# A change to a kernel

A Trainium2 kernel in raw Bass. Each change is traced through the code before it is run; then its result is given, and at the end why.

## The inputs

From the reference program:

~~~python
D_MODEL = 1024
BATCH = 1
SEQ = 256
DEPTH = 2
GRID_W = 64
CTX_LEN = 256
N_MOD = 9
RET_HEADS = 4
RET_DK = 256
RET_DV = 512
RET_CHUNK = 128
ATT_HEADS = 8
ATT_KV_HEADS = 2
ATT_HD = 128
Q_BLOCK = 128
FFN_DIM = 2816
ROPE_THETA = 10000.0
EPS = 1e-6
N_RET = (DEPTH + 1) // 2
N_ATT = DEPTH // 2
ADA_SCALE = 0.5
kernel_name = "hybrid_retention_gqa_macaron_dit"
F32 = jnp.float32
_drawn_inputs = setup_inputs
def setup_inputs(seed: int = 0) -> dict:
    key = jax.random.key(seed)
    ks = jax.random.split(key, 20)
    D = D_MODEL
    nrm = lambda k, shp, fan: jax.random.normal(k, shp, F32) * fan ** -0.5
    ret_in = RET_HEADS * (2 * RET_DK + 2 * RET_DV)
    att_in = (ATT_HEADS + 2 * ATT_KV_HEADS) * ATT_HD
    base = jnp.log(-jnp.log1p(-(2.0 ** (-5.0 - jnp.arange(RET_HEADS, dtype=F32)))))
    return {
        "x": jax.random.normal(ks[0], (BATCH, SEQ, D), F32),
        "c": jax.random.normal(ks[1], (BATCH, D), F32),
        "ctx": jax.random.normal(ks[2], (BATCH, CTX_LEN, D), F32),
        "c_ctx": jax.random.normal(ks[3], (D,), F32),
        "ada_w": nrm(ks[4], (DEPTH, D, N_MOD * D), D) * ADA_SCALE,
        "ada_b": 0.01 * jax.random.normal(ks[5], (DEPTH, N_MOD * D), F32),
        "norm_g": 1.0 + 0.02 * jax.random.normal(ks[6], (DEPTH, 3, D), F32),
        "ffn_w1": nrm(ks[7], (DEPTH, 2, D, 2 * FFN_DIM), D),
        "ffn_w2": nrm(ks[8], (DEPTH, 2, FFN_DIM, D), FFN_DIM),
        "ret_w_in": nrm(ks[9], (N_RET, D, ret_in), D),
        "ret_w_out": nrm(ks[10], (N_RET, RET_HEADS * RET_DV, D), RET_HEADS * RET_DV),
        "ret_decay_f": base[None] + 0.01 * jax.random.normal(ks[11], (N_RET, RET_HEADS), F32),
        "ret_decay_b": base[None] + 0.01 * jax.random.normal(ks[12], (N_RET, RET_HEADS), F32),
        "att_w_qkv": nrm(ks[13], (N_ATT, D, att_in), D),
        "att_w_o": nrm(ks[14], (N_ATT, ATT_HEADS * ATT_HD, D), ATT_HEADS * ATT_HD),
        "att_q_gain": 1.0 + 0.02 * jax.random.normal(ks[15], (N_ATT, ATT_HD), F32),
        "att_k_gain": 1.0 + 0.02 * jax.random.normal(ks[16], (N_ATT, ATT_HD), F32),
        "final_g": 1.0 + 0.02 * jax.random.normal(ks[17], (D,), F32),
    }
def setup_inputs(seed=0):
    import zlib
    import numpy as np
    out = dict(_drawn_inputs(seed))
    spreads = {}
    factors = {'ada_b': 4.237, 'norm_g': 5.705, 'att_q_gain': 8.0, 'att_k_gain': 8.0, 'final_g': 2.869}
    for name, (base, spread) in spreads.items():
        noise = np.random.default_rng([zlib.crc32(name.encode()), seed]).standard_normal(out[name].shape)
        drawn = base * np.exp(spread * noise) if base else spread * noise
        out[name] = __import__('jax').numpy.asarray(drawn.astype(out[name].dtype))
    for name, factor in factors.items():
        out[name] = (out[name] * factor).astype(out[name].dtype)
    return out
~~~

## The kernel

This version passes the check below. Parts that the changes do not touch are left out, as marked.

~~~python
from contextlib import ExitStack
import concourse.bass as bass
from concourse import mybir
F32 = mybir.dt.float32
F32R = mybir.dt.float32r
ALU = mybir.AluOpType
ACT = mybir.ActivationFunctionType
AX_X = mybir.AxisListType.X
P = 128
D = 1024
KD = D // P
LAT = 256
CTX = 256
N = LAT + CTX
DEPTH = 2
NMOD = 9
FFN = 2816
EPS = 1e-6
RH, RDK, RDV = 4, 256, 512
AH, AKV, AHD = 8, 2, 128
UNIT = 2048
HALVES = (12, 10)
ADA = 256
ADA_L = NMOD * D // ADA
ADA_PRO = 8
BAND = 384
UNITS_FFN = sum(HALVES) + 2 * KD
UNITS_RET_HEAD = 8
U_FFN = {(0, 0): 0}
U_RET = UNITS_FFN
U_FFN[(0, 1)] = U_RET + RH * UNITS_RET_HEAD
U_FFN[(1, 0)] = U_FFN[(0, 1)] + UNITS_FFN
U_GQA = U_FFN[(1, 0)] + UNITS_FFN
U_FFN[(1, 1)] = U_GQA + 10
U_END = U_FFN[(1, 1)] + UNITS_FFN
G_FFN = {(0, 0): 0, (0, 1): 22, (1, 0): 44, (1, 1): 66}
ROW_NG, ROW_FG, ROW_C, ROW_CX, ROW_QG, ROW_KG, ROWS = 144, 192, 200, 208, 216, 217, 218
C_ID, C_ONE, C_D, C_RC, C_RS, C_AC, C_AS, C_END = 0, 128, 256, 640, 896, 1152, 1408, 1664
CH_Q, CH_K, CH_V, CH_S = 4, 6, 8, 12
CH_GV, CH_GQ, CH_GO, CH_GP = 2, 4, 8, 12
S_NORM = {(0, 0): 0, (0, 1): 1, (0, 2): 6, (1, 0): 7, (1, 1): 8, (1, 2): 15}
S_RET, S_GQA, S_FIN = 2, 9, 16
ADA_RUNS = [(0, 12), (20, 30), (32, 38), (U_FFN[(0, 1)], U_FFN[(0, 1)] + 12),
            (U_FFN[(0, 1)] + 20, U_FFN[(0, 1)] + 30), (U_FFN[(1, 0)], U_FFN[(1, 0)] + 12),
            (U_FFN[(1, 0)] + 20, U_FFN[(1, 0)] + 22)]
def unit_sizes():
    runs = []
    for key in sorted(U_FFN):
        u = U_FFN[key]
        for rows in HALVES:
            runs += [(u, rows, UNIT), (u + rows, KD, rows * P)]
            u += rows + KD
        if key == (0, 0):
            runs.append((U_RET, RH * UNITS_RET_HEAD, UNIT))
        if key == (1, 0):
            runs.append((U_GQA, 10, UNIT))
    return runs
def ada_slice(u):
    a = ADA_PRO
    for first, end in ADA_RUNS:
        if first <= u < end:
            return a + u - first
        a += end - first
    return None
assert sum(end - first for first, end in ADA_RUNS) + ADA_PRO == DEPTH * ADA_L
def bodies(u, count, lag=0):
    at = [ada_slice(u + 2 * b - lag) for b in range(count)]
    runs, lo = [], 0
    for b in range(1, count + 1):
        if b == count or (at[b] is None) != (at[lo] is None) or (at[lo] is not None and at[b] - at[lo] != 2 * (b - lo)):
            runs.append((lo, b, None if at[lo] is None else at[lo] - 2 * lo))
            lo = b
    return runs
class Steps:
    def __init__(self, sem):
        self.sem, self.base, self.it, self.per, self.local = sem, 0, 0, 0, 0
    def enter(self, it, per):
        self.base += self.local
        self.it, self.per, self.local = it, per, 0
    def leave(self, count):
        assert self.local == self.per, (self.local, self.per)
        self.base, self.it, self.per, self.local = self.base + self.per * count, 0, 0, 0
    def mark(self, ins):
        ins.then_inc(self.sem, 1)
        self.local += 1
        return self.it * self.per + (self.base + self.local)
def build(nc, x, ctx, vecs, dec, consts, ada_w, units, out):
    stack = ExitStack()
    with stack:
        def sb(name, shape, dt=F32):
            return stack.enter_context(nc.sbuf_tensor(name, shape, dt))
        def sem(name):
            return stack.enter_context(nc.semaphore(name))
        xT = sb("xT", [P, KD, N])
        h_hi = sb("h_hi", [P, KD, N], F32R)
        h_lo = sb("h_lo", [P, KD, N], F32R)
        a_hi = sb("a_hi", [P, 15, N], F32R)
        a_lo = sb("a_lo", [P, 15, N], F32R)
        raw = sb("raw", [P, 2, UNIT])
        w_hi = sb("w_hi", [P, 2, UNIT], F32R)
        w_lo = sb("w_lo", [P, 2, UNIT], F32R)
        ada = sb("ada", [P, UNIT])
        acc = sb("acc", [P, 2, ADA])
        park = sb("park", [P, 8, N])
        tmp = sb("tmp", [P, 2, N])
        full = sb("full", [P, 2, N])
        ssum = sb("ssum", [P, N])
        sq = sb("sq", [P, N])
        diag = sb("diag", [P, N])
        cst = sb("cst", [P, C_END])
        band = sb("band", [P, 2, BAND])
        vecT = sb("vecT", [P, ROWS])
        modT = sb("modT", [P, DEPTH * NMOD * KD, 2])
        sT = sb("sT", [P, KD, 2])
        aff = sb("aff", [P, KD, 2])
        gate = sb("gate", [P, KD, 2])
        sd = sb("sd", [P, 4])
        rs = sb("rs", [P, 4])
        lg = sb("lg", [P, 2 * RH])
        dec_row = sb("dec_row", [1, 2 * RH])
        smx, snb, sden, sinv = (band[:, 0, 2 * AH * i:2 * AH * (i + 1)] for i in range(4))
        mark = sb("mark", [P, 1])
        job_diag = [diag, acc[:, :, :].rearrange("p c n -> p (c n)")]
        pair = stack.enter_context(nc.psum_tensor("pair", [P, 2, 2, N], F32))
        ps_s = stack.enter_context(nc.psum_tensor("ps_s", [P, N], F32))
        psx = stack.enter_context(nc.psum_tensor("psx", [P, 3, N], F32))
        ident = cst[:, C_ID:C_ID + P]
        ones = cst[:, C_ONE:C_ONE + P]
        diff = cst[:, C_D:C_D + BAND]
# ... lines 130 to 139 left out
        S = {n: sem(n) for n in names}
        raw_landed = [S["raw_landed0"], S["raw_landed1"]]
        ada_landed = [S["ada_landed0"], S["ada_landed1"]]
        pro_landed = [S[f"pro_landed{a}"] for a in range(ADA_PRO)]
        def f32(ap):
            return ap.bitcast(F32)
# ... lines 146 to 151 left out
        def _(sp):
            def load_unit(u, j, size, wait):
                if wait:
                    sp.wait_ge(S["lo_ready"], u - 1)
                sp.dma_start(raw[:, j:j + 1, 0:size], units[bass.ds(u, 1), :, 0:size].rearrange("u p n -> p u n")
                             ).then_inc(raw_landed[j], 16)
            def load_ada_half(a, half):
                cols = slice(half * UNIT // 2, (half + 1) * UNIT // 2)
                sp.dma_start(ada[:, cols].unsqueeze(1), ada_w[bass.ds(a, 1), :, cols].rearrange("u p n -> p u n")
                             ).then_inc(ada_landed[half], 16)
            def load_ada(a):
                if isinstance(a, int) and a == ADA_PRO:
                    sp.wait_ge(S["pro_mm"], 3)
                    load_ada_half(a, 0)
                else:
                    sp.wait_ge(S["acc_ready"], a - ADA_PRO)
                load_ada_half(a, 1)
                if not (isinstance(a, int) and a == DEPTH * ADA_L - 1):
                    sp.wait_ge(S["acc_half"], a - (ADA_PRO - 1))
                    load_ada_half(a + 1, 0)
            sp.dma_start(cst[:, :], consts).then_inc(S["consts_in"], 16)
# ... lines 173 to 175 left out
            def load_pro(a):
                sp.dma_start(pro_slot[a], ada_w[a]).then_inc(pro_landed[a], 16)
# ... lines 178 to 184 left out
            load_pro(6)
            def stream(u, count, size):
                def body(it, a0):
                    for j in range(2):
                        if isinstance(it, int) and u + it == 0:
                            if j == 0:
                                sp.wait_ge(S["pro_mm"], 2)
                            else:
                                sp.wait_ge(S["x_tr"], KD)
                                load_pro(3)
                                load_pro(7)
                                sp.wait_ge(S["pro_acc"], 3)
                            load_unit(j, j, size, False)
                        else:
                            load_unit(u + 2 * it + j, j, size, True)
                        if a0 is not None:
                            load_ada(a0 + 2 * it + j)
                for lo, hi, a0 in bodies(u, count // 2, lag=2):
                    if u + lo == 0 or (a0 is not None and a0 + 2 * lo == ADA_PRO):
                        body(lo, a0)
                        lo += 1
                    if hi == lo + 1:
                        body(lo, a0)
                    elif hi > lo:
                        with sp.Fori(lo, hi) as it:
                            body(it, a0)
            for u0, count, size in unit_sizes():
                stream(u0, count, size)
            outv = out.rearrange("(t p) d -> p t d", p=P)
            for t in range(2):
# ... lines 215 to 219 left out
        def _(pe):
            mm = nc.tensor.matmul
            def mm3(dst, whi, wlo, xhi, xlo, start, stop):
                mm(dst, wlo, xhi, start=start, stop=False)
                mm(dst, whi, xlo, start=False, stop=False)
                return mm(dst, whi, xhi, start=False, stop=stop)
            def wait_unit(u):
                if not isinstance(u, int) or u > 0:
                    pe.wait_ge(S["pair_free"], u + 1)
                pe.wait_ge(S["lo_ready"], u + 1)
            def rows_sum(src, s, tiles, bank=ps_s):
                for t in range(tiles):
                    last = mm(bank[:, 8 + t:9 + t], src[:, t * P:(t + 1) * P], ones[:, 0:1], start=True, stop=True)
                last.then_inc(S["st_sum"], 1)
            def rows_bcast(bank, s, width, src=None):
                pe.wait_ge(S["st_diag"], s + 1)
                mm(bank[:, 0:width], ones, (diag if src is None else src)[:, 0:width], start=True, stop=True).then_inc(S["st_bcast"], 1)
            def ada_mm(a):
                pe.wait_ge(S["acc_ready"], a - (ADA_PRO - 1))
                for c in range(2):
                    for cond in range(2):
                        last = mm(ps_s[:, 2 * c + cond:2 * c + cond + 1], acc[:, cond, c * P:(c + 1) * P],
                                  ones[:, 0:1], start=True, stop=True)
                last.then_inc(S["ada_mm"], 1)
            def unit_cols(u, j, width, h0, halfway=None):
# ... lines 245 to 248 left out
                for k in range(KD):
                    if k == KD // 2 and halfway is not None:
                        halfway()
                    pe.wait_ge(S["h_ready"], h0 + k + 1)
# ... lines 253 to 266 left out
            def unit_down(u, j, rows, width, u_gu):
                wait_unit(u)
                for r in range(rows):
                    pe.wait_ge(S["pair_free"], u_gu + r + 3)
                    last = mm3(pair[:, j, 0, 0:width], w_hi[:, j, r * P:(r + 1) * P], w_lo[:, j, r * P:(r + 1) * P],
                               a_hi[:, r, 0:width], a_lo[:, r, 0:width], r == 0, r == rows - 1)
                last.then_inc(S["pe_unit"], 1)
            def norm(n, u_prev, tiles, bank=1):
                pe.wait_ge(S["ss_ready"], NSS[n])
                rows_sum(ssum, n, tiles)
                rows_bcast(psx[:, bank], n, tiles * P)
            def ffn(l, f, width):
                u = U_FFN[(l, f)]
                h0 = H0[(l, 2 * f)]
                for half, rows in enumerate(HALVES):
                    for lo, hi, a0 in bodies(u, rows // 2):
                        with pe.Fori(lo, hi) as it:
                            for j in range(2):
                                unit_gu(u + 2 * it + j, j, width, h0)
                                if a0 is not None:
                                    ada_mm(a0 + 2 * it + j)
                    u_gu, u = u, u + rows
                    for lo, hi, a0 in bodies(u, KD // 2):
                        with pe.Fori(lo, hi) as it:
                            for j in range(2):
                                unit_down(u + 2 * it + j, j, rows, width, u_gu)
                                if a0 is not None:
                                    ada_mm(a0 + 2 * it + j)
                    u += KD
# ... lines 296 to 302 left out
            def x_transposes(d):
                xin = park[:, :, :].rearrange("p (t a) n -> p t (a n)", t=4)
                if d >= 4:
                    pe.wait_ge(S["x_up"], d - 3)
                for t in range(4):
                    last = nc.tensor.transpose(pair[:, (d % 4) // 2, d % 2, t * P:(t + 1) * P],
                                               xin[:, t, d * P:(d + 1) * P], ident)
                last.then_inc(S["x_tr"], 1)
            def pro_slice(a):
                pe.wait_ge(pro_landed[a], 16)
                w = pro_slot[a].rearrange("p (k c n) -> p k c n", k=KD, c=2)
                for c in range(2):
                    for k in range(KD):
                        last = mm(ps_s[:, 16 + 4 * a + 2 * c:18 + 4 * a + 2 * c], w[:, k, c], sT[:, k, :],
                                  start=k == 0, stop=k == KD - 1)
                last.then_inc(S["pro_mm"], 1)
# ... lines 319 to 325 left out
            def pro_rows(i):
                pe.wait_ge(S["pro_acc"], i + 1)
                for c in range(2):
                    for cond in range(2):
                        q = 16 + 4 * (4 + i) + 2 * c + cond
                        last = mm(ps_s[:, q:q + 1], pro_acc[i][:, cond, c * P:(c + 1) * P], ones[:, 0:1],
                                  start=True, stop=True)
                return last
# ... lines 334 to 340 left out
            ffn(0, 0, N)
            pe.wait_ge(S["mod_ready"], MODS_NORM[(0, 1)])
            norm(1, 0, 4)
            def retention(hd):
                U = U_RET + 8 * hd
# ... lines 346 to 381 left out
                for c in range(2):
                    for k in range(KD):
                        last = mm3(pair[:, 1, c], whi[:, k, c], wlo[:, k, c], h_hi[:, k], h_lo[:, k],
                                   k == 0, k == KD - 1)
                        if c == 1 and k == 2:
                            pe.wait_ge(S["o_copied"], 4 * hd + 4)
                            rows_bcast(psx[:, 1], S_RET + hd, N)
# ... lines 389 to 411 left out
            ffn(0, 1, N)
            pe.wait_ge(S["mod_ready"], MODS_NORM[(1, 0)])
            norm(S_NORM[(1, 0)], 0, 4)
            ffn(1, 0, N)
            pe.wait_ge(S["mod_ready"], MODS_NORM[(1, 1)])
            norm(S_NORM[(1, 1)], 0, 4)
            h0 = H0[(1, 1)]
            U = U_GQA
            def job_sum(job):
                pe.wait_ge(S["g_sq"], job + 1)
                pe.wait_ge(S["st_sqrt"], S_GQA + job)
                rows_sum(sq if job % 2 else ssum, S_GQA + job, 4)
            def job_bcast(job):
                if job >= 2:
                    pe.wait_ge(S["kn_norm"], job - 1)
                rows_bcast(psx[:, job % 2], S_GQA + job, N, job_diag[job % 2])
# ... lines 428 to 510 left out
        def _(act):
            fn = nc.scalar.activation
            def split_hi(base, it, off, mul=2, size=UNIT):
                slot = off % 2
                act.wait_ge(raw_landed[slot], it * (8 * mul) + 16 * ((base + off) // 2 + 1))
                v = it * mul + (base + off)
                if not isinstance(v, int) or v >= 2:
                    act.wait_ge(S["pe_unit"], v)
                fn(w_hi[:, slot, 0:size], raw[:, slot, 0:size], ACT.Copy).then_inc(S["hi_ready"], 1)
            def square_x(d, slot, ss, width, wait):
                if wait is not None:
                    act.wait_ge(S["pair_free"], wait)
                if not isinstance(ss, int) or ss or d >= 2:
                    act.wait_ge(S["ss_ready"], d + (ss - 1))
                fn(full[:, slot:slot + 1, 0:width], xT[:, bass.ds(d, 1), 0:width], ACT.Square).then_inc(S["x_sq"], 1)
            def norm(n, l, third, width, split=None, bank=ps_s):
                if split is not None:
                    split_hi(split - 1, 0, 1)
                act.wait_ge(S["st_sum"], n + 1)
                fn(sd[:, 0:width // P], bank[:, 8:8 + width // P], ACT.Sqrt, scale=1.0 / D, bias=EPS
                   ).then_inc(S["st_sqrt"], 1)
                if l is None:
                    return
                h0 = H0[(l, third)]
                q0 = (l * NMOD + 3 * third) * KD
                def affine(d):
                    act.wait_ge(S["t_ready"], h0 + d + 1)
                    if d >= 2:
                        act.wait_ge(S["h_ready"], h0 + d - 1)
                    for cond in range(width // 256):
                        cols = slice(cond * 256, (cond + 1) * 256)
                        last = fn(full[:, d % 2, cols], tmp[:, d % 2, cols], ACT.Identity,
                                  scale=aff[:, d, cond:cond + 1], bias=modT[:, q0 + d, cond:cond + 1])
                    last.then_inc(S["n_full"], 1)
                for d in range(KD):
                    affine(d)
                    act.wait_ge(S["n_full"], h0 + d + 1)
                    fn(h_hi[:, d, 0:width], full[:, d % 2, 0:width], ACT.Copy).then_inc(S["n_hi"], 1)
            def ffn(l, f, width):
                u = U_FFN[(l, f)]
                g = G_FFN[(l, f)]
                nc.scalar.preload_act_table(ACT.Silu)
                for half, rows in enumerate(HALVES):
                    with act.Fori(0, rows // 2) as it:
                        for j in range(2):
                            uu = u + 2 * it + j
                            gg = g + 2 * it + j
                            act.wait_ge(S["pe_unit"], uu + 2)
                            fn(tmp[:, j, 0:width], pair[:, j, 0, 0:width], ACT.Silu).then_inc(S["silu_ready"], 1)
                            act.wait_ge(S["u_ready"], gg + 1)
                            fn(a_hi[:, bass.ds(2 * it + j, 1), 0:width], full[:, j:j + 1, 0:width], ACT.Copy
                               ).then_inc(S["u_hi"], 1)
                            split_hi(u, it, j + 2)
                    u += rows
                    g += rows
                    last = (l, f, half) == (1, 1, 1)
                    def dbody(it, last_body=False):
                        for j in range(2):
                            if half and not (isinstance(it, int) and 2 * it + j == 0):
                                square_x(2 * it + (j - 1), (j + 1) % 2, SS0[(l, f)], width, u + 2 * it + (j + 2))
                            if half and last_body and j == 1:
                                square_x(KD - 1, 1, SS0[(l, f)], width, u + KD + 2)
                            elif not (last and last_body):
                                split_hi(u, it, j + 2, 2, UNIT if last_body else rows * P)
                    if half:
                        nc.scalar.preload_act_table(ACT.Sqrt)
                    dbody(0)
                    with act.Fori(1, KD // 2 - 1) as it:
                        dbody(it)
                    dbody(KD // 2 - 1, True)
                    u += KD
# ... lines 582 to 602 left out
            def retention(hd):
                U = U_RET + 8 * hd
# ... lines 605 to 657 left out
            ffn(0, 1, N)
            norm(S_NORM[(1, 0)], 1, 0, N, U_FFN[(1, 0)] + 1)
            ffn(1, 0, N)
            norm(S_NORM[(1, 1)], 1, 1, N, U_GQA + 1)
            U = U_GQA
            def job_square(job):
                if job >= 2:
                    act.wait_ge(S["st_sum"], S_GQA + job - 1)
                fn((sq if job % 2 else ssum)[:, :], park[:, job, :], ACT.Square).then_inc(S["g_sq"], 1)
            def root(job):
                act.wait_ge(S["st_sum"], S_GQA + job + 1)
                act.wait_ge(S["st_diag"], S_GQA + job)
                fn(sd[:, :], ps_s[:, 8:12], ACT.Sqrt, scale=1.0 / AHD, bias=EPS).then_inc(S["st_sqrt"], 1)
            def job_swap(job):
                w = (1 if job < 2 else 2) * LAT
                act.wait_ge(S["kn_norm"], job + 1)
                fn(tmp[0:P // 2, 0, 0:w], full[P // 2:P, job % 2, 0:w], ACT.Copy)
                fn(tmp[P // 2:P, 0, 0:w], full[0:P // 2, job % 2, 0:w], ACT.Copy).then_inc(S["kn_swap"], 1)
            def job_hi(job):
                act.wait_ge(S["kn_ready"], job + 1)
                fn(a_hi[:, job if job < 2 else CH_GQ + job - 2, :], full[:, job % 2, :], ACT.Copy
                   ).then_inc(S["kn_hi"], 1)
# ... lines 680 to 707 left out
            def probs(hh, qb):
                act.wait_ge(S["nb_ready"], hh + 1)
                n = 2 * hh + qb
                fn(park[:, 2 * (hh % 2) + qb, :], pair[:, hh % 2, qb], ACT.Exp, bias=snb[:, n:n + 1],
                   scale=AHD ** -0.5, accum_out=sden[:, n:n + 1]).then_inc(S["p_exp"], 1)
            def scale(hh):
                act.wait_ge(S["inv_ready"], hh + 1)
                for qb in range(2):
                    n = 2 * hh + qb
                    pb = park[:, 2 * (hh % 2) + qb, :]
                    fn(pb, pb, ACT.Copy, scale=sinv[:, n:n + 1]).then_inc(S["p_ready"], 1)
# ... lines 719 to 738 left out
            for i in range(4):
                if i < 3:
                    split_hi(U, 0, 8 + i)
                for d in (2 * i, 2 * i + 1):
                    square_x(d, d % 2, SS_GQA, LAT, U + 9 + i)
            norm(S_NORM[(1, 2)], 1, 2, LAT, U_FFN[(1, 1)] + 1)
            ffn(1, 1, LAT)
            norm(S_FIN, None, 0, LAT)
        @block.vector
        def _(dve):
            V = nc.vector
            step = Steps(S["dve_step"])
            def after(value):
                dve.wait_ge(S["dve_step"], value)
            def split_lo(v, slot, size=UNIT):
                dve.wait_ge(S["hi_ready"], v + 1)
                V.tensor_tensor(w_lo[:, slot, 0:size], raw[:, slot, 0:size], f32(w_hi[:, slot, 0:size]), ALU.subtract
                                ).then_inc(S["lo_ready"], 1)
            def ada_sum(a, half):
                w = ada[:, :].rearrange("p (k n) -> p k n", k=KD)
                dve.wait_ge(ada_landed[half], (a - (ADA_PRO - 1)) * 16)
                if half:
                    dve.wait_ge(S["acc_half"], a - (ADA_PRO - 1))
                ready = {}
                for k in range(half * KD // 2, (half + 1) * KD // 2):
                    for cond in range(2):
                        s = sT[:, k, cond:cond + 1]
                        if k == 0:
                            ins = V.tensor_scalar(acc[:, cond, :], w[:, k], s, None, ALU.mult)
                        else:
                            if k % (KD // 2):
                                after(ready[cond])
                            ins = V.scalar_tensor_tensor(out=acc[:, cond, :], in0=w[:, k], scalar=s,
                                                         in1=acc[:, cond, :], op0=ALU.mult, op1=ALU.add)
                        if (k + 1) % (KD // 2) == 0 and cond == 1:
                            ins.then_inc(S[("acc_half", "acc_ready")[half]], 1)
                        else:
                            ready[cond] = step.mark(ins)
            def ada_end(a):
                ada_out(a)
                if not (isinstance(a, int) and a == DEPTH * ADA_L - 1):
                    ada_sum(a + 1, 0)
            def ada_out(a):
                dve.wait_ge(S["ada_mm"], a - (ADA_PRO - 1))
                V.tensor_tensor(modT[:, bass.ds(2 * a, 2), :], ps_s[:, 0:4].rearrange("p (c o) -> p c o", o=2),
                                vecT[:, bass.ds(2 * a, 2)].unsqueeze(2).to_broadcast([P, 2, 2]), ALU.add
                                ).then_inc(S["mod_ready"], 1)
            ADA_STEPS = 2 * KD - 2
            def zero_sums():
                after(step.mark(V.memset(ssum[:, :], 0.0)))
            def add_square(d, slot, ss, width):
                dve.wait_ge(S["x_sq"], d + (ss + 1))
                if not isinstance(ss, int) or ss or d:
                    dve.wait_ge(S["ss_ready"], d + ss)
                V.tensor_tensor(ssum[:, 0:width], ssum[:, 0:width], full[:, slot, 0:width], ALU.add
                                ).then_inc(S["ss_ready"], 1)
            def norm_rstd(n, width, dst=diag):
                tiles = width // P
                dve.wait_ge(S["st_sqrt"], n + 1)
                r = step.mark(V.reciprocal(rs[:, 0:tiles], sd[:, 0:tiles]))
                after(r)
                for t in range(tiles):
                    last = V.tensor_scalar(dst[:, t * P:(t + 1) * P], ident, rs[:, t:t + 1], None, ALU.mult)
                last.then_inc(S["st_diag"], 1)
            def norm(n, l, third, width, split=None):
                g0 = ROW_NG + (3 * l + third) * KD
                q0 = (l * NMOD + 3 * third) * KD
                if MODS_NORM[(l, third)]:
                    dve.wait_ge(S["mod_ready"], MODS_NORM[(l, third)])
                V.scalar_tensor_tensor(out=aff[:, :, :], in0=modT[:, q0 + KD:q0 + 2 * KD, :], scalar=1.0,
                                       in1=vecT[:, g0:g0 + KD].unsqueeze(2).to_broadcast([P, KD, 2]),
                                       op0=ALU.add, op1=ALU.mult)
                if n:
                    norm_rstd(n, width)
                if split is not None:
                    split_lo(split, 1)
                dve.wait_ge(S["st_bcast"], n + 1)
                h0 = H0[(l, third)]
                def t(d):
                    V.tensor_tensor(tmp[:, d % 2, 0:width], xT[:, d, 0:width], psx[:, 1, 0:width], ALU.mult
                                    ).then_inc(S["t_ready"], 1)
                t(0)
                t(1)
                for d in range(KD):
                    if d + 2 < KD:
                        dve.wait_ge(S["n_full"], h0 + d + 1)
                        t(d + 2)
                    dve.wait_ge(S["n_hi"], h0 + d + 1)
                    V.tensor_tensor(h_lo[:, d, 0:width], full[:, d % 2, 0:width], f32(h_hi[:, d, 0:width]), ALU.subtract
                                    ).then_inc(S["h_ready"], 1)
                dve.wait_ge(S["h_ready"], h0 + KD)
            def gates(l, m, factor):
                q = (l * NMOD + m) * KD
                after(step.mark(V.tensor_scalar(gate[:, :, :], modT[:, q:q + KD, :], factor, None, ALU.mult)))
            def add_x(d, src, width, done):
                dd = bass.ds(d, 1)
                for cond in range(width // 256):
                    cols = slice(cond * 256, (cond + 1) * 256)
                    ins = V.scalar_tensor_tensor(out=xT[:, dd, cols], in0=src[:, cols].unsqueeze(1),
                                                 scalar=gate[:, dd, cond], in1=xT[:, dd, cols],
                                                 op0=ALU.mult, op1=ALU.add)
                if done:
                    ins.then_inc(S["pair_free"], 1)
            def ffn(l, f, width):
                u = U_FFN[(l, f)]
                g = G_FFN[(l, f)]
                for half, rows in enumerate(HALVES):
                    def body(it, a0):
                        for j in range(2):
                            uu = u + 2 * it + j
                            gg = g + 2 * it + j
                            if a0 is not None:
                                ada_sum(2 * it + (a0 + j), 1)
                            dve.wait_ge(S["silu_ready"], gg + 1)
                            V.tensor_tensor(full[:, j, 0:width], tmp[:, j, 0:width], pair[:, j, 1, 0:width], ALU.mult
                                            ).then_inc(S["u_ready"], 1)
                            dve.wait_ge(S["u_hi"], gg + 1)
                            dve.wait_ge(S["u_ready"], gg + 1)
                            cc = bass.ds(2 * it + j, 1)
                            V.tensor_tensor(a_lo[:, cc, 0:width], full[:, j:j + 1, 0:width],
                                            f32(a_hi[:, cc, 0:width]), ALU.subtract).then_inc(S["pair_free"], 1)
                            if a0 is not None:
                                ada_end(2 * it + (a0 + j))
                            split_lo(uu + 2, j)
                    for lo, hi, a0 in bodies(u, rows // 2):
                        if hi == lo + 1:
                            body(lo, a0)
                            continue
                        with dve.Fori(lo, hi) as it:
                            step.enter(it - lo if lo else it, 0 if a0 is None else 2 * ADA_STEPS)
                            body(it, a0)
                        step.leave(hi - lo)
                    u += rows
                    g += rows
                    if half == 0:
                        dve.wait_ge(S["mod_ready"], MODS_AT[(l, f)])
                        gates(l, 6 * f + 2, 0.5)
                    else:
                        zero_sums()
                    def dbody(it, a0, last_body=False):
                        for j in range(2):
                            uu = u + 2 * it + j
                            if a0 is not None:
                                ada_sum(2 * it + (a0 + j), 1)
                            if half and not (isinstance(it, int) and 2 * it + j == 0):
                                add_square(2 * it + (j - 1), (j + 1) % 2, SS0[(l, f)], width)
                            dve.wait_ge(S["pe_unit"], uu + 2)
                            add_x(2 * it + j, pair[:, j, 0], width, True)
                            if a0 is not None:
                                ada_end(2 * it + (a0 + j))
                            if half and last_body and j == 1:
                                add_square(KD - 1, 1, SS0[(l, f)], width)
                            elif not (last and last_body):
                                split_lo(uu + 2, j, UNIT if last_body else rows * P)
                    last = (l, f, half) == (1, 1, 1)
                    for lo, hi, a0 in bodies(u, KD // 2):
                        if lo == 0:
                            dbody(0, a0)
                            lo = 1
                        if min(hi, KD // 2 - 1) > lo:
                            with dve.Fori(lo, min(hi, KD // 2 - 1)) as it:
                                step.enter(it - lo, 0 if a0 is None else 2 * ADA_STEPS)
                                dbody(it, a0)
                            step.leave(min(hi, KD // 2 - 1) - lo)
                        if hi == KD // 2:
                            dbody(KD // 2 - 1, a0, True)
                    u += KD
            dve.wait_ge(S["vec_tr"], 1)
            V.tensor_copy(vecT[:, :], psx[:, 0, 0:ROWS]).then_inc(S["vec_up"], 1)
            zero_sums()
            def pro_sum(i):
                a = ADA_PRO - 4 + i
                w = pro_slot[a].rearrange("p (k n) -> p k n", k=KD)
                dve.wait_ge(pro_landed[a], 16)
                ready = {}
                for k in range(KD):
                    for cond in range(2):
                        s = sT[:, k, cond:cond + 1]
                        if k == 0:
                            ins = V.tensor_scalar(pro_acc[i][:, cond, :], w[:, k], s, None, ALU.mult)
                        else:
                            after(ready[cond])
                            ins = V.scalar_tensor_tensor(out=pro_acc[i][:, cond, :], in0=w[:, k], scalar=s,
                                                         in1=pro_acc[i][:, cond, :], op0=ALU.mult, op1=ALU.add)
                        if k == KD - 1 and cond == 1:
                            ins.then_inc(S["pro_acc"], 1)
                        else:
                            ready[cond] = step.mark(ins)
            dve.wait_ge(S["s_rdy"], 1)
            for i in range(3):
                pro_sum(i)
            dve.wait_ge(S["dec_exp"], 1)
            V.tensor_scalar(lg[:, :], lg[:, :], -1.0, None, ALU.mult).then_inc(S["pair_free"], 2)
            for d in range(KD):
                add_square(d, d % 2, 0, N)
            pro_sum(3)
            norm_rstd(0, N)
            split_lo(0, 0)
            split_lo(1, 1)
            dve.wait_ge(S["pro_mm"], 5)
            dve.wait_ge(S["vec_up"], 1)
            V.tensor_tensor(modT[:, 0:2 * ADA_PRO, :], ps_s[:, 16:16 + 4 * ADA_PRO].rearrange("p (q o) -> p q o", o=2),
                            vecT[:, 0:2 * ADA_PRO].unsqueeze(2).to_broadcast([P, 2 * ADA_PRO, 2]), ALU.add
                            ).then_inc(S["mod_up"], 1)
            dve.wait_ge(S["mod_up"], 1)
            norm(0, 0, 0, N)
            ada_sum(ADA_PRO, 0)
            ffn(0, 0, N)
            norm(1, 0, 1, N, U_RET + 1)
            gates(0, 5, 1.0)
            def add_o_square(hd, e):
                dve.wait_ge(S["o_sq"], 4 * hd + (e + 1))
                if e > 1:
                    dve.wait_ge(S["o_sum"], 3 * hd + (e - 1))
                V.tensor_tensor(ssum[:, :], ssum[:, :], full[:, e % 2, :], ALU.add).then_inc(S["o_sum"], 1)
            def retention(hd):
                U = U_RET + 8 * hd
                for j in range(8):
                    p = j % 2
                    if j < 2:
                        ch, sc = (CH_Q, 1.0) if j == 0 else (CH_K, RDK ** -0.5)
                        dve.wait_ge(S["q_ctx_hi"], 2 * hd + (j + 1))
                        x1, x2 = pair[:, p, 0, 0:LAT], pair[:, p, 1, 0:LAT]
                        V.tensor_tensor(tmp[:, 0, 0:LAT], x1, rcos, ALU.mult)
                        step.mark(V.tensor_tensor(tmp[:, 0, LAT:N], x2, rsin, ALU.mult))
                        V.tensor_tensor(tmp[:, 1, 0:LAT], x2, rcos, ALU.mult)
                        v = step.mark(V.tensor_tensor(tmp[:, 1, LAT:N], x1, rsin, ALU.mult))
                        after(v - 1)
                        V.tensor_tensor(full[:, j, 0:LAT], tmp[:, 0, 0:LAT], tmp[:, 0, LAT:N], ALU.subtract)
                        after(v)
                        V.tensor_tensor(full[:, j, LAT:N], tmp[:, 1, 0:LAT], tmp[:, 1, LAT:N], ALU.add
                                        ).then_inc(S["rot_ready"], 1)
                        for cols, src, name in ((slice(LAT, N), pair[:, p, :, LAT:N], "q_ctx_hi"),
                                                (slice(0, LAT), full[:, j, :].rearrange("p (c n) -> p c n", c=2), "q_lat_hi")):
                            dve.wait_ge(S[name], 2 * hd + (j + 1))
                            dve.wait_ge(S["rot_ready"], 2 * hd + (j + 1))
                            ins = V.scalar_tensor_tensor(out=a_lo[:, ch:ch + 2, cols], in0=src, scalar=sc,
                                                         in1=f32(a_hi[:, ch:ch + 2, cols]), op0=ALU.mult,
                                                         op1=ALU.subtract)
                        ins.then_inc(S["pair_free"], 1)
                    elif j < 4:
                        if j == 2:
                            lf, lb = lg[:, bass.ds(hd, 1)], lg[:, bass.ds(hd + RH, 1)]
                            V.tensor_scalar(o_buf[:, 0, 0:BAND], diff, 0.0, lf, ALU.max, ALU.mult).then_inc(S["e_pre"], 1)
                            V.tensor_scalar(tmp[:, 0, 0:BAND], diff, -1.0, 0.0, ALU.mult, ALU.max)
                            v = step.mark(V.tensor_scalar(tmp[:, 1, 0:BAND], diff, -1.0, float(LAT), ALU.mult, ALU.add))
                            V.tensor_scalar(o_buf[:, 2, 0:BAND], diff, float(LAT), lf, ALU.add, ALU.mult).then_inc(S["e_pre"], 1)
                            after(v)
                            V.tensor_scalar(o_buf[:, 1, 0:BAND], tmp[:, 0, 0:BAND], lb, None, ALU.mult).then_inc(S["e_pre"], 1)
                            V.tensor_scalar(o_buf[:, 3, 0:BAND], tmp[:, 1, 0:BAND], lb, None, ALU.mult).then_inc(S["e_pre"], 1)
                            dve.wait_ge(S["e_exp"], hd + 1)
                            dve.wait_ge(S["e_pre"], 4 * hd + 4)
                            V.scalar_tensor_tensor(out=tmp[:, 0, 0:BAND], in0=diff, scalar=0.0, in1=o_buf[:, 0, 0:BAND],
                                                   op0=ALU.is_ge, op1=ALU.mult)
                            v = step.mark(V.scalar_tensor_tensor(out=tmp[:, 1, 0:BAND], in0=diff, scalar=0.0,
                                                                 in1=o_buf[:, 1, 0:BAND], op0=ALU.is_le, op1=ALU.mult))
                            V.tensor_tensor(band[:, 1, :], o_buf[:, 2, 0:BAND], o_buf[:, 3, 0:BAND], ALU.add)
                            after(v)
                            step.mark(V.tensor_tensor(band[:, 0, :], tmp[:, 0, 0:BAND], tmp[:, 1, 0:BAND], ALU.add))
                        dve.wait_ge(S["v_hi"], 2 * hd + (j - 1))
                        cols = slice((j - 2) * 256, (j - 1) * 256)
                        V.tensor_tensor(a_lo[:, CH_V:CH_V + 4, cols],
                                        pair[:, p, :, :].rearrange("p b (t n) -> p (b t) n", t=2),
                                        f32(a_hi[:, CH_V:CH_V + 4, cols]), ALU.subtract).then_inc(S["pair_free"], 1)
                        if j == 3:
                            after(band_step(step))
                            near, far = band[:, 0], band[:, 1]
                            lo_, hi_ = slice(P, BAND), slice(0, LAT)
                            def masked(g):
                                dve.wait_ge(S["s_mm"], 3 * hd + (g + 1))
                                m0, m1 = ((far[:, lo_], near[:, lo_]), (far[:, hi_], near[:, hi_]),
                                          (near[:, lo_], near[:, hi_]))[g]
                                V.tensor_tensor(tmp[:, g % 2, 0:LAT], psx[:, g, 0:LAT], m0, ALU.mult)
                                V.tensor_tensor(tmp[:, g % 2, LAT:N], psx[:, g, LAT:N], m1, ALU.mult
                                                ).then_inc(S["ms_ready"], 1)
                            def masked_lo(g):
                                dve.wait_ge(S["ms_hi"], 3 * hd + (g + 1))
                                dve.wait_ge(S["ms_ready"], 3 * hd + (g + 1))
                                V.tensor_tensor(a_lo[:, CH_S + g, :], tmp[:, g % 2, :], f32(a_hi[:, CH_S + g, :]),
                                                ALU.subtract).then_inc(S["s_split"], 1)
# ... lines 1019 to 1041 left out
                        def og(e):
                            V.tensor_tensor(tmp[:, e % 2, :], o_buf[:, e, :],
                                            psx[:, 1] if e < 2 else sg_buf[:, e, :], ALU.mult
                                            ).then_inc(S["og_ready"], 1)
                        def og_lo(e):
                            dve.wait_ge(S["og_hi"], 4 * hd + (e + 1))
                            dve.wait_ge(S["og_ready"], 4 * hd + (e + 1))
                            V.tensor_tensor(a_lo[:, e, :], tmp[:, e % 2, :], f32(a_hi[:, e, :]), ALU.subtract
                                            ).then_inc(S["og_lo"], 1)
# ... lines 1051 to 1064 left out
                    else:
# ... lines 1066 to 1070 left out
                        for i in range(4):
                            src = (pair[:, p, 0], pair[:, p, 1], psx[:, 0], psx[:, 2])[i]
                            add_x((j - 6) * 4 + i, src, N, i == 3)
                    split_lo(U + (j + 2), j % 2)
            def band_step(s):
                return s.it * s.per + (s.base + s.local)
            RET_STEPS = 2 * 2 + 3 + 1 + 4 + 1
# ... lines 1078 to 1084 left out
            ffn(0, 1, N)
            norm(S_NORM[(1, 0)], 1, 0, N, U_FFN[(1, 0)] + 1)
            ffn(1, 0, N)
            norm(S_NORM[(1, 1)], 1, 1, N, U_GQA + 1)
            U = U_GQA
            def job_rstd(job):
                norm_rstd(S_GQA + job, N, job_diag[job % 2])
            def job_lo(job):
                ch = job if job < 2 else CH_GQ + job - 2
                dve.wait_ge(S["kn_hi"], job + 1)
                dve.wait_ge(S["kn_ready"], job + 1)
                V.tensor_tensor(a_lo[:, ch, :], full[:, job % 2, :], f32(a_hi[:, ch, :]), ALU.subtract
                                ).then_inc(S["kn_lo"], 1)
            def job_rotate(job):
# ... lines 1099 to 1119 left out
                V.tensor_tensor(buf[:, 0:w], tmp[:, 1, 0:w], sin_part[:, 0:w], ALU.add).then_inc(S["kn_ready"], 1)
            split_lo(U + 2, 0)
            job_rstd(0)
            job_rstd(1)
# ... lines 1124 to 1126 left out
            V.tensor_tensor(a_lo[:, CH_GV:CH_GV + 2, :], pair[:, 1, :, :], f32(a_hi[:, CH_GV:CH_GV + 2, :]), ALU.subtract
                            ).then_inc(S["pair_free"], 1)
            split_lo(U + 3, 1)
            for i in range(4):
                if i:
                    job_rotate(1 + i)
                job_rstd(2 + i)
                split_lo(U + 4 + i, i % 2)
            def peak(hh):
                dve.wait_ge(S["sc_mm"], 2 * hh + 2)
                n = slice(2 * hh, 2 * hh + 2)
                v = step.mark(V.reduce_max(smx[:, n], pair[:, hh % 2, :, :], AX_X))
                after(v)
                V.tensor_scalar(snb[:, n], smx[:, n], -AHD ** -0.5, None, ALU.mult).then_inc(S["nb_ready"], 1)
            def sums(hh):
                dve.wait_ge(S["p_exp"], 2 * hh + 2)
                n = slice(2 * hh, 2 * hh + 2)
                V.reciprocal(sinv[:, n], sden[:, n]).then_inc(S["inv_ready"], 1)
            peak(0)
            peak(1)
            sums(0)
            job_rotate(5)
            job_lo(5)
            sums(1)
            for hh in range(AH):
                for b in range(2):
                    dve.wait_ge(S["pt_hi"], 2 * hh + b + 1)
                    V.tensor_tensor(a_lo[:, CH_GP + b, :], psx[:, b], f32(a_hi[:, CH_GP + b, :]), ALU.subtract
                                    ).then_inc(S["pt_lo"], 1)
                if hh + 2 < AH:
                    peak(hh + 2)
                dve.wait_ge(S["oT_hi"], hh + 1)
                cs = slice((hh % 2) * LAT, (hh % 2 + 1) * LAT)
                V.tensor_tensor(a_lo[:, CH_GO + hh // 2, cs], psx[:, 2, 0:LAT], f32(a_hi[:, CH_GO + hh // 2, cs]),
                                ALU.subtract).then_inc(S["oT_lo"], 1)
                if hh + 2 < AH:
                    sums(hh + 2)
            gates(1, 5, 1.0)
            zero_sums()
            for i in range(4):
                if i:
                    split_lo(U + 7 + i, (i + 1) % 2)
                    for d in (2 * i - 2, 2 * i - 1):
                        add_square(d, d % 2, SS_GQA, LAT)
                dve.wait_ge(S["pe_unit"], U + 7 + i + 1)
                for c in range(2):
                    add_x(2 * i + c, pair[:, i % 2, c], LAT, c == 1)
            for d in (KD - 2, KD - 1):
                add_square(d, d % 2, SS_GQA, LAT)
            norm(S_NORM[(1, 2)], 1, 2, LAT, U_FFN[(1, 1)] + 1)
            ffn(1, 1, LAT)
            norm_rstd(S_FIN, LAT)
            dve.wait_ge(S["st_bcast"], S_FIN + 1)
            for d in range(KD):
                if d >= 2:
                    dve.wait_ge(S["fin_tr"], d - 1)
                V.scalar_tensor_tensor(out=tmp[:, d % 2, 0:LAT], in0=xT[:, d, 0:LAT], scalar=vecT[:, ROW_FG + d:ROW_FG + d + 1],
                                       in1=psx[:, 1, 0:LAT], op0=ALU.mult, op1=ALU.mult).then_inc(S["fin_ready"], 1)
            dve.wait_ge(S["fin_tr"], KD)
            for t in range(2):
                V.tensor_copy(park[:, 2 * t:2 * t + 2, :], pair[:, t, :, :]).then_inc(S["fin_copied"], 1)
NSS = {0: 8, 1: 16, 6: 36, 7: 44, 8: 52, 15: 60, 16: 68}
H0 = {(0, 0): 0, (0, 1): 8, (0, 2): 16, (1, 0): 24, (1, 1): 32, (1, 2): 40}
SS0 = {(0, 0): 8, (0, 1): 36, (1, 0): 44, (1, 1): 60}
SS_RET, SS_GQA = 16, 52
MODS_NORM = {(0, 0): 0, (0, 1): 28, (0, 2): 28, (1, 0): 50, (1, 1): 64, (1, 2): 64}
MODS_AT = {(0, 0): 12, (0, 1): 28, (1, 0): 62, (1, 1): 64}
def packed_units(w1, w2, ret_in, ret_out, qkv, wo):
    import numpy as np
    units = np.zeros((U_END, P, UNIT), np.float32)
    def put(u, block):
        units[u, :, :block.shape[0] * block.shape[2]] = block.transpose(1, 0, 2).reshape(P, -1)
    for (l, f), u in U_FFN.items():
        up = w1[l, f].reshape(KD, P, 2, FFN // P, P)
        down = w2[l, f].reshape(FFN // P, P, KD, P)
        r0 = 0
        for rows in HALVES:
            for r in range(rows):
                units[u + r] = up[:, :, :, r0 + r].transpose(1, 2, 0, 3).reshape(P, UNIT)
            for d in range(KD):
                put(u + rows + d, down[r0:r0 + rows, :, d])
            u, r0 = u + rows + KD, r0 + rows
    win = ret_in.reshape(KD, P, -1)
    wout = ret_out.reshape(-1, P, D)
    for hd in range(RH):
        cols = (RDK * hd, D + RDK * hd, 2 * D + RDV * hd, 2 * D + RDV * hd + 256,
                4 * D + RDV * hd, 4 * D + RDV * hd + 256)
        for j, c in enumerate(cols):
            put(U_RET + 8 * hd + j, win[:, :, c:c + 256])
        for j in range(2):
            put(U_RET + 8 * hd + 6 + j, wout[4 * hd:4 * hd + 4, :, j * 512:(j + 1) * 512])
    for j, c in enumerate((D, D + 256, 0, 256, 512, 768)):
        put(U_GQA + j, qkv.reshape(KD, P, -1)[:, :, c:c + 256])
    for j in range(4):
        put(U_GQA + 6 + j, wo.reshape(KD, P, D)[:, :, j * 256:(j + 1) * 256])
    return units
def shape_constants():
    import numpy as np
    f = np.float32
    t = np.arange(LAT).astype(f)
    half = RDK // 2
    freq = (f(10000.0) ** (-np.arange(half, dtype=f) / f(half))).astype(f)
    ang = (freq[:, None] * t[None]).astype(f)
    quarter = AHD // 4
    qf = (f(10000.0) ** (-np.arange(quarter, dtype=f) / f(quarter))).astype(f)
    row, col = (np.arange(LAT) // 64).astype(f), (np.arange(LAT) % 64).astype(f)
    ax = np.concatenate([qf[:, None] * row[None], qf[:, None] * col[None]]).astype(f)
    sin = np.sin(ax.astype(np.float64))
    parts = [np.eye(P), np.ones((P, P)), np.arange(BAND)[None] - P - np.arange(P)[:, None],
             np.cos(ang.astype(np.float64)), np.sin(ang.astype(np.float64)),
             np.tile(np.cos(ax.astype(np.float64)), (2, 1)), np.concatenate([-sin, sin])]
    return np.concatenate(parts, axis=1).astype(f)
def kernel(**inputs):
    import numpy as np
    import concourse.bacc as bacc
    from concourse.bass_utils import run_bass_kernel_spmd
    i = {k: np.asarray(v) for k, v in inputs.items()}
    arrays = {
        "x": i["x"][0], "ctx": i["ctx"][0],
        "vecs": np.concatenate([i[n].reshape(-1, P) for n in
                                ("ada_b", "norm_g", "final_g", "c", "c_ctx", "att_q_gain", "att_k_gain")]),
        "dec": np.concatenate([i["ret_decay_f"], i["ret_decay_b"]], axis=1),
        "consts": shape_constants(),
        "ada_w": i["ada_w"].reshape(DEPTH, KD, P, ADA_L, ADA).transpose(0, 3, 2, 1, 4).reshape(-1, P, UNIT),
        "units": packed_units(i["ffn_w1"], i["ffn_w2"], i["ret_w_in"][0], i["ret_w_out"][0],
                              i["att_w_qkv"][0], i["att_w_o"][0]),
# ... lines 1253 to 1255 left out
    args = [nc.dram_tensor(k, a.shape, mybir.dt.from_np(a.dtype), kind="ExternalInput").ap() for k, a in arrays.items()]
    out = nc.dram_tensor("out", (LAT, D), F32, kind="ExternalOutput").ap()
# ... lines 1258 to 1261 left out
~~~

## The check

Each version is built for the chip and then run in the instruction-level simulator with its race detector on. The run must end, and the outputs must be finite and agree with the reference within bounds. A version can fail by a data race, a semaphore race, a deadlock, NaN or inf, wrong values, a read of memory that it has not written, or a refusal by the build. The simulator fills memory that was never written with NaN and refuses most reads of bytes that still belong to an earlier tile.

## Change 1, to the kernel above

~~~diff
--- before.py
+++ after.py
@@ -40,9 +40,8 @@
 CH_GV, CH_GQ, CH_GO, CH_GP = 2, 4, 8, 12
 S_NORM = {(0, 0): 0, (0, 1): 1, (0, 2): 6, (1, 0): 7, (1, 1): 8, (1, 2): 15}
 S_RET, S_GQA, S_FIN = 2, 9, 16
-ADA_RUNS = [(0, 12), (20, 30), (32, 38), (U_FFN[(0, 1)], U_FFN[(0, 1)] + 12),
-            (U_FFN[(0, 1)] + 20, U_FFN[(0, 1)] + 30), (U_FFN[(1, 0)], U_FFN[(1, 0)] + 12),
-            (U_FFN[(1, 0)] + 20, U_FFN[(1, 0)] + 22)]
+ADA_RUNS = [(2, 12), (16, 30), (U_FFN[(0, 1)], U_FFN[(0, 1)] + 12), (U_FFN[(0, 1)] + 20, U_FFN[(0, 1)] + 30),
+            (U_FFN[(1, 0)], U_FFN[(1, 0)] + 12), (U_FFN[(1, 0)] + 20, U_FFN[(1, 0)] + 26)]
 def unit_sizes():
     runs = []
     for key in sorted(U_FFN):
@@ -67,7 +66,8 @@
     at = [ada_slice(u + 2 * b - lag) for b in range(count)]
     runs, lo = [], 0
     for b in range(1, count + 1):
-        if b == count or (at[b] is None) != (at[lo] is None) or (at[lo] is not None and at[b] - at[lo] != 2 * (b - lo)):
+        if (b == count or (at[b] is None) != (at[lo] is None) or at[b] == DEPTH * ADA_L - 2
+                or (at[lo] is not None and at[b] - at[lo] != 2 * (b - lo))):
             runs.append((lo, b, None if at[lo] is None else at[lo] - 2 * lo))
             lo = b
     return runs
@@ -934,7 +934,6 @@
             pro_sum(3)
             norm_rstd(0, N)
             split_lo(0, 0)
-            split_lo(1, 1)
             dve.wait_ge(S["pro_mm"], 5)
             dve.wait_ge(S["vec_up"], 1)
             V.tensor_tensor(modT[:, 0:2 * ADA_PRO, :], ps_s[:, 16:16 + 4 * ADA_PRO].rearrange("p (q o) -> p q o", o=2),
@@ -942,6 +941,7 @@
                             ).then_inc(S["mod_up"], 1)
             dve.wait_ge(S["mod_up"], 1)
             norm(0, 0, 0, N)
+            split_lo(1, 1)
             ada_sum(ADA_PRO, 0)
             ffn(0, 0, N)
             norm(1, 0, 1, N, U_RET + 1)
@@ -1189,8 +1189,8 @@
 H0 = {(0, 0): 0, (0, 1): 8, (0, 2): 16, (1, 0): 24, (1, 1): 32, (1, 2): 40}
 SS0 = {(0, 0): 8, (0, 1): 36, (1, 0): 44, (1, 1): 60}
 SS_RET, SS_GQA = 16, 52
-MODS_NORM = {(0, 0): 0, (0, 1): 28, (0, 2): 28, (1, 0): 50, (1, 1): 64, (1, 2): 64}
-MODS_AT = {(0, 0): 12, (0, 1): 28, (1, 0): 62, (1, 1): 64}
+MODS_NORM = {(0, 0): 0, (0, 1): 24, (0, 2): 24, (1, 0): 46, (1, 1): 64, (1, 2): 64}
+MODS_AT = {(0, 0): 10, (0, 1): 36, (1, 0): 58, (1, 1): 64}
 def packed_units(w1, w2, ret_in, ret_out, qkv, wo):
     import numpy as np
     units = np.zeros((U_END, P, UNIT), np.float32)
~~~

### Trace

1. The hunks in order.
 - `ADA_RUNS`: moves which units carry an ada slice; touches the `ada` and `acc` buffers and the `ada_landed`, `acc_half`, `acc_ready`, `ada_mm` and `mod_ready` counts.
 - `bodies`: adds a run break where `at[b] == DEPTH * ADA_L - 2`, which is 70.
 - DVE prologue: `split_lo(1, 1)` moves from before the `pro_mm` wait to after `norm(0, 0, 0, N)`; touches `w_lo` slot 1 and `lo_ready`.
 - `MODS_NORM` and `MODS_AT`: new thresholds on `mod_ready`.

2. Unit bases: `UNITS_FFN` = 22 + 16 = 38, `U_RET` = 38, then FFNs at 70 and 108, `U_GQA` = 146, last FFN at 156. New run lengths are 10+14+12+10+12+6 = 64, plus 8 is 72, so the assert holds. Slices: units 2..11 carry 8..17; 16..29 carry 18..31; 70..81 carry 32..43; 90..99 carry 44..53; 108..119 carry 54..65; 128..133 carry 66..71.

3. Does the new break isolate the last pair? On DVE, `bodies(128, 5)` has at = [66, 68, 70, None, None], giving (0,2,66), (2,3,66), (3,5,None). The middle run takes `body(lo, a0)` with integers 70 and 71, so `ada_end` sees an integer 71 and skips slice 72. On SP with lag 2, at = [None, 66, 68, 70, None]; run (3,4,64) is also static, so `load_ada(71)` stops there. The break does its job.

4. Do step counts still match? `ada_sum(a, 1)` marks 7 and `ada_sum(a + 1, 0)` marks 7, so a traced body marks 28 = 2 * `ADA_STEPS`. For units 12..19, at = [None, None, 18, 20]; the pieces are dbody(0), Fori(1,2) with per 0, Fori(2,3) with per 28, and the last dbody static. `leave` holds in each.

5. Thresholds. `mod_ready` is one per slice from 8. After unit 11 it is 10 = `MODS_AT[(0,0)]`, and gate m=2 needs slices 8..11, a count of 4. After FFN (0,0) it is 24; `norm` (0,2) reads q 48..63, slices 24..31, exactly 24. `MODS_AT[(0,1)]` = 36 follows slice 43; gate m=8 needs slices 32..35. 46 follows slice 53; `norm` (1,0) needs slices 36..43. 58 follows slice 65; the gate needs 44..47. All are reachable and sufficient.

6. SP start-up with the moved first slice. `bodies(0, 6, lag=2)` evaluates units -2, 0, 2, 4, 6, 8, giving at = [None, None, 8, 10, 12, 14] and runs (0,2,None), (2,6,4). SP emits body(0): units 0 and 1. Then body(1, None): `load_unit(2)` waits `lo_ready` >= 1 and `load_unit(3)` waits `lo_ready` >= 2. Then body(2, 4), because 4 + 4 equals `ADA_PRO`: first `load_unit(4, 0, size, True)`, whose `sp.wait_ge(S["lo_ready"], u - 1)` asks for 3, and only afterwards `load_ada(8)`.

7. Can `lo_ready` reach 3 before `load_ada(8)`? Each increment comes from `split_lo`. In the DVE stream the order is `split_lo(0, 0)`, `norm(0, 0, 0, N)`, `split_lo(1, 1)`, `ada_sum(ADA_PRO, 0)`, `ffn(0, 0, N)`. Two increments precede `ada_sum`. The third is `split_lo(uu + 2, j)` in the first FFN body, after `ada_sum`.

8. What does `ada_sum(8, 0)` wait on? `dve.wait_ge(ada_landed[half], (a - (ADA_PRO - 1)) * 16)` is `ada_landed[0]` >= 16. That semaphore rises through `load_ada_half(a, 0)`; slice 8's first half is issued in `load_ada`, under `a == ADA_PRO`, behind the wait of step 6. Some SP start-up lines are left out, but the printed branch is the one that loads this half. Thus SP waits for `split_lo(2)`, behind DVE's `ada_sum`, while DVE waits for SP's load behind that wait: a cycle. Before the change, at = [None, 8, ...] put `load_ada(8)` right after `load_unit(2)`, which asked only for 1, so the cycle is new.

9. Could the move of `split_lo(1, 1)` break or rescue this? It changes only when count 2 arrives. PE unit 1 needs `lo_ready` 2, and the printed `norm` code on DVE and ACT does not wait on `lo_ready`. ACT's prologue order is left out. Count 3 is still missing either way. PE's `ada_mm` and the `acc` chain come later and cannot free either side.

10. Weighing: slice mapping, run break, step counts and thresholds are consistent. The start-up cycle between SP at `lo_ready` >= 3 and DVE at `ada_landed[0]` >= 16 is independent of timing and met before the first FFN body on DVE. The forecast is a hang.

Verdict before the run: it deadlocks (chance of passing: 4 in 100).

### Result

The version deadlocked.

~~~text
DeadlockException: Deadlock detected!
simulate(): machine quiescent with 14 timeline(s) still parked — deadlock:
  Core 0: DVE waits for SP, SP waits for DVE.
  The program has branches, so an instruction said to be still to come may never run.
  Core 0: DVE is stuck at I-6933 (TensorScalarPtr, kernel.py:767): ada_landed0 (Sem106) is 0 and must be >= 16. SP I-79 (DMACopy, kernel.py:160) would add 16, but comes 1 instruction after I-77, where SP is stuck; 27 more instructions would add to it.
  Core 0: SP is stuck 
~~~

## Trying a fix

Step 8 found it: DVE I-6933 needs `ada_landed0` at 16; SP I-79 would supply it, behind I-77, whose own line is cut but fits step 6's `lo_ready` wait. Slice 8's first half can be issued before `load_unit(4)`; SP's side leaves the new mapping alone.

~~~diff
--- before.py
+++ after.py
@@ -161,8 +161,5 @@
                              ).then_inc(ada_landed[half], 16)
             def load_ada(a):
-                if isinstance(a, int) and a == ADA_PRO:
-                    sp.wait_ge(S["pro_mm"], 3)
-                    load_ada_half(a, 0)
-                else:
+                if not (isinstance(a, int) and a == ADA_PRO):
                     sp.wait_ge(S["acc_ready"], a - ADA_PRO)
                 load_ada_half(a, 1)
@@ -197,4 +194,7 @@
                             load_unit(j, j, size, False)
                         else:
+                            if isinstance(it, int) and a0 is not None and a0 + 2 * it + j == ADA_PRO:
+                                sp.wait_ge(S["pro_mm"], 3)
+                                load_ada_half(ADA_PRO, 0)
                             load_unit(u + 2 * it + j, j, size, True)
                         if a0 is not None:
~~~

SP passes `lo_ready` >= 2, then issues slice 8's first half behind `pro_mm` >= 3. DVE finishes `ada_sum(8, 0)`, enters the first body, and `split_lo(2, 0)` gives count 3; SP then loads unit 4 and the second half. Each half is still loaded once, in order. The remaining risk is a fault hidden behind the hang in the remapped slices, whose counts recompute correctly. Chance of passing: 88 in 100.

The patched version passed the check.

The run confirms that the start-up cycle is gone and that the remapped slices give accepted values with no reported race; the patched version was not run on a chip. The patch cures the fault: slice 8's first half is now issued ahead of the wait that needed DVE's first FFN body. It adds no wait, drops none and keeps the whole change. Both edits passed together, so neither is proven alone.

## Why change 1 failed

The rule comes from the code: a wait ends only if the increment it needs is not itself queued behind that wait. In the original, slice 8's load stood behind `lo_ready` >= 1, which `split_lo(0, 0)` met before `ada_sum`.

A chip would hang too: the cycle is in the program's own waits, and the Trainium skill's page on debugging hangs lists unsatisfiable semaphore waits as a cause.

The trace in hindsight. The forecast of the trace was right. Step 6 decided it, by placing `load_ada(8)` behind the wait for count 3, and steps 7 and 8 closed the cycle.

Step 8 noted SP start-up lines left out. The run shows that none of them had landed slice 8's first half by the time DVE needed it. Step 9 noted ACT's prologue as unseen, but the cycle does not depend on it.

The patched version keeps the new `ADA_RUNS`, the run break, the moved `split_lo(1, 1)` and the thresholds, and its pass agrees with steps 3, 4 and 5, which had cleared the break, the step counts and the thresholds.

To carry over. When a change shifts which loop trip issues a prefetch, compare the semaphore count that the producer must wait for ahead of that load with the increments the consumer has issued before its first wait on it. If those increments fall short of the count, and nothing else can supply the rest without that load, break the cycle: for example, issue the first load ahead of that wait, once its buffer is free.
